# A change to a kernel

A Trainium2 kernel in Tile for eight cores. Each change is traced through the code before it is run; then its result is given, and at the end why.

## The reference

~~~python
import jax, jax.numpy as jnp
from jax import lax
import numpy as np
D_MODEL = 2048
BATCH = 1
SEQ = 256
DEPTH = 1
GRID_W = 64
D_ATTN = D_MODEL // 2
HEAD_DIM = 128
N_ATTN_HEADS = D_ATTN // HEAD_DIM
WIN_R = 8
WIN_C = 16
D_REC = D_MODEL - D_ATTN
REC_BLOCKS = 8
REC_BLOCK_W = D_REC // REC_BLOCKS
CONV_W = 4
C_RG = 8.0
D_IN_PROJ = 3 * D_ATTN + 2 * D_REC
D_FF = -(-8 * D_MODEL // (3 * 256)) * 256
D_PLE = 256
EPS = 1e-6
NEG_INF = -1e9
kernel_name = "hymba_natten_rglru_sandwich_encoder"
def rms_norm(x, g):
    x32 = x.astype(jnp.float32)
    y = x32 * lax.rsqrt(jnp.mean(x32 * x32, axis=-1, keepdims=True) + EPS)
    return (y * g.astype(jnp.float32)).astype(x.dtype)
def neighborhood_attention(q, k, v, rpb):
    B, S, H, Dh = q.shape
    rows = S // GRID_W
    kr = min(WIN_R, rows)
    cols = jnp.arange(GRID_W)
    cstart = jnp.clip(cols - WIN_C // 2, 0, GRID_W - WIN_C)
    col_ok = (cols[None, :] >= cstart[:, None]) & (cols[None, :] < cstart[:, None] + WIN_C)
    dc_idx = jnp.clip(cols[None, :] - cols[:, None] + WIN_C - 1, 0, 2 * WIN_C - 2)
    bias_col = jnp.where(col_ok[None, None], rpb.astype(jnp.float32)[:, :, dc_idx], NEG_INF)
    scale = HEAD_DIM ** -0.5
    qg = (q * scale).reshape(B, rows, GRID_W, H, Dh)
    kg = k.reshape(B, rows, GRID_W, H, Dh)
    vg = v.reshape(B, rows, GRID_W, H, Dh)
    def row_block(r):
        rstart = jnp.clip(r - kr // 2, 0, rows - kr)
        q_r = lax.dynamic_index_in_dim(qg, r, axis=1, keepdims=False)
        k_r = lax.dynamic_slice_in_dim(kg, rstart, kr, axis=1)
        v_r = lax.dynamic_slice_in_dim(vg, rstart, kr, axis=1)
        dr_idx = rstart + jnp.arange(kr) - r + WIN_R - 1
        bias = jnp.take(bias_col, dr_idx, axis=1)
        s = jnp.einsum('bqhd,bkwhd->bhkqw', q_r, k_r,
                       preferred_element_type=jnp.float32) + bias
        pr = jax.nn.softmax(s, axis=(2, 4)).astype(v.dtype)
        return jnp.einsum('bhkqw,bkwhd->bqhd', pr, v_r)
    out = lax.map(row_block, jnp.arange(rows))
    return out.transpose(1, 0, 2, 3, 4).reshape(B, S, H * Dh)
def linear_scan(a, b):
    def combine(l, r):
        return (l[0] * r[0], r[0] * l[1] + r[1])
    return lax.associative_scan(combine, (a, b), axis=1)[1]
def rglru_bidirectional(xr, conv_w, conv_b, w_a, b_a, w_i, b_i, lam):
    B, S, _ = xr.shape
    left = CONV_W // 2
    xp = jnp.pad(xr, ((0, 0), (left, CONV_W - 1 - left), (0, 0)))
    xc = conv_b + xp[:, 0:S] * conv_w[0]
    for j in range(1, CONV_W):
        xc = xc + xp[:, j:j + S] * conv_w[j]
    xb = xc.reshape(B, S, REC_BLOCKS, REC_BLOCK_W)
    r_gate = jax.nn.sigmoid(
        jnp.einsum('bsnc,zncd->zbsnd', xb, w_a).reshape(2, B, S, D_REC) + b_a[:, None, None, :])
    i_gate = jax.nn.sigmoid(
        jnp.einsum('bsnc,zncd->zbsnd', xb, w_i).reshape(2, B, S, D_REC) + b_i[:, None, None, :])
    log_a = -C_RG * r_gate.astype(jnp.float32) * jax.nn.softplus(-lam.astype(jnp.float32))[:, None, None, :]
    a = jnp.exp(log_a)
    bterm = jnp.sqrt(-jnp.expm1(2.0 * log_a)) * i_gate.astype(jnp.float32) * xc.astype(jnp.float32)[None]
    h_fwd = linear_scan(a[0], bterm[0])
    h_bwd = jnp.flip(linear_scan(jnp.flip(a[1], axis=1), jnp.flip(bterm[1], axis=1)), axis=1)
    return (h_fwd + h_bwd).astype(xr.dtype)
def setup_float32(seed: int = 0) -> dict:
    key = jax.random.key(0)
    ks = jax.random.split(key, 32)
    f32 = jnp.float32
    def nrm(k, shape, scale):
        return jax.random.normal(k, shape, f32) * scale
    def gain(k, n):
        return 1.0 + 0.02 * jax.random.normal(k, (DEPTH, n), f32)
    u = jax.random.uniform(ks[10], (DEPTH, 2, D_REC), f32, minval=0.9, maxval=0.999)
    a0 = u ** (1.0 / C_RG)
    lam = jnp.log(a0) - jnp.log1p(-a0)
    return {
        "x": nrm(ks[0], (BATCH, SEQ, D_MODEL), 1.0),
        "p": nrm(ks[1], (DEPTH, BATCH, SEQ, D_PLE), 1.0),
        "g_mix_pre": gain(ks[2], D_MODEL),
        "w_in": nrm(ks[3], (DEPTH, D_MODEL, D_IN_PROJ), D_MODEL ** -0.5),
        "rpb": nrm(ks[4], (DEPTH, N_ATTN_HEADS, 2 * WIN_R - 1, 2 * WIN_C - 1), 0.02),
        "conv_w": nrm(ks[5], (DEPTH, CONV_W, D_REC), CONV_W ** -0.5),
        "conv_b": nrm(ks[6], (DEPTH, D_REC), 0.01),
        "w_rg_a": nrm(ks[7], (DEPTH, 2, REC_BLOCKS, REC_BLOCK_W, REC_BLOCK_W), REC_BLOCK_W ** -0.5),
        "b_rg_a": nrm(ks[8], (DEPTH, 2, D_REC), 0.01),
        "w_rg_i": nrm(ks[9], (DEPTH, 2, REC_BLOCKS, REC_BLOCK_W, REC_BLOCK_W), REC_BLOCK_W ** -0.5),
        "b_rg_i": nrm(ks[11], (DEPTH, 2, D_REC), 0.01),
        "lam": lam,
        "g_attn_out": gain(ks[12], D_ATTN),
        "g_rec_out": gain(ks[13], D_REC),
        "w_out": nrm(ks[14], (DEPTH, D_ATTN + D_REC, D_MODEL), (D_ATTN + D_REC) ** -0.5),
        "g_mix_post": gain(ks[15], D_MODEL),
        "g_ffn_pre": gain(ks[16], D_MODEL),
        "w_ffn_gate": nrm(ks[17], (DEPTH, D_MODEL, D_FF), D_MODEL ** -0.5),
        "w_ffn_up": nrm(ks[18], (DEPTH, D_MODEL, D_FF), D_MODEL ** -0.5),
        "w_ffn_down": nrm(ks[19], (DEPTH, D_FF, D_MODEL), D_FF ** -0.5),
        "g_ffn_post": gain(ks[20], D_MODEL),
        "g_ple_pre": gain(ks[21], D_MODEL),
        "w_ple_gate": nrm(ks[22], (DEPTH, D_MODEL, D_MODEL), D_MODEL ** -0.5),
        "w_ple_proj": nrm(ks[23], (DEPTH, D_PLE, D_MODEL), D_PLE ** -0.5),
        "g_ple_post": gain(ks[24], D_MODEL),
    }
def reference_float32(x, p, g_mix_pre, w_in, rpb, conv_w, conv_b, w_rg_a, b_rg_a, w_rg_i, b_rg_i,
              lam, g_attn_out, g_rec_out, w_out, g_mix_post, g_ffn_pre, w_ffn_gate,
              w_ffn_up, w_ffn_down, g_ffn_post, g_ple_pre, w_ple_gate, w_ple_proj, g_ple_post):
    B, S, _ = x.shape
    h = x
    for i in range(DEPTH):
        hn = rms_norm(h, g_mix_pre[i])
        u = hn @ w_in[i]
        q, k, v, xr, yg = jnp.split(
            u, [D_ATTN, 2 * D_ATTN, 3 * D_ATTN, 3 * D_ATTN + D_REC], axis=-1)
        attn = neighborhood_attention(
            q.reshape(B, S, N_ATTN_HEADS, HEAD_DIM),
            k.reshape(B, S, N_ATTN_HEADS, HEAD_DIM),
            v.reshape(B, S, N_ATTN_HEADS, HEAD_DIM), rpb[i])
        rec = rglru_bidirectional(xr, conv_w[i], conv_b[i], w_rg_a[i], b_rg_a[i],
                                  w_rg_i[i], b_rg_i[i], lam[i]) * jax.nn.gelu(yg)
        mixed = jnp.concatenate(
            [rms_norm(attn, g_attn_out[i]), rms_norm(rec, g_rec_out[i])], axis=-1) @ w_out[i]
        h = h + rms_norm(mixed, g_mix_post[i])
        fn = rms_norm(h, g_ffn_pre[i])
        ff = (jax.nn.silu(fn @ w_ffn_gate[i]) * (fn @ w_ffn_up[i])) @ w_ffn_down[i]
        h = h + rms_norm(ff, g_ffn_post[i])
        gate = jax.nn.sigmoid(rms_norm(h, g_ple_pre[i]) @ w_ple_gate[i])
        ple = p[i] @ w_ple_proj[i]
        h = h + rms_norm(gate * ple, g_ple_post[i])
    return h
_drawn_inputs = setup_float32
def setup_float32(seed=0):
    import zlib
    import numpy as np
    out = dict(_drawn_inputs(seed))
    spreads = {}
    factors = {'rpb': 5.932,
     'b_rg_a': 31.33,
     'b_rg_i': 8.0,
     'g_attn_out': 17.079,
     'g_rec_out': 16.081,
     'g_mix_post': 3.761,
     'g_ffn_pre': 3.951,
     'g_ffn_post': 19.011,
     'g_ple_pre': 32.015,
     'g_ple_post': 25.097}
    for name, (base, spread) in spreads.items():
        noise = np.random.default_rng([zlib.crc32(name.encode()), seed]).standard_normal(out[name].shape)
        drawn = base * np.exp(spread * noise) if base else spread * noise
        out[name] = __import__('jax').numpy.asarray(drawn.astype(out[name].dtype))
    for name, factor in factors.items():
        out[name] = (out[name] * factor).astype(out[name].dtype)
    return out
def setup_inputs():
    return {k: jnp.asarray(v).astype(jnp.bfloat16) for k, v in setup_float32(0).items()}
def reference(**inputs):
    out = reference_float32(**{k: v.astype(jnp.float32) for k, v in inputs.items()})
    return jax.tree.map(lambda v: v.astype(jnp.bfloat16), out)
~~~

## The kernel

This version passes the check below. Parts that the changes do not touch are left out, as marked.

~~~python
import concourse.bass as bass
from concourse import mybir
from concourse.masks import make_identity
F32 = mybir.dt.float32
BF16 = mybir.dt.bfloat16
U16 = mybir.dt.uint16
ACT = mybir.ActivationFunctionType
ALU = mybir.AluOpType
AX = mybir.AxisListType
ALL = ("core_a", "core_b", "hbm")
EPS = 1e-6
NEG = -1e9
P = 128
D = 2048
KD = 16
FF = 704
PAD_W = 64
def input_shard_spec():
    return {
        "rpb": (None, ALL, None, None),
        "conv_w": (None, None, ALL),
        "conv_b": (None, ALL),
# ... lines 23 to 39 left out
def kernel(tc, ins, outs):
# ... lines 41 to 43 left out
    with (
# ... lines 45 to 48 left out
        tc.tile_pool(name="dram", bufs=1, space=bass.MemoryType.DRAM) as dram,
        tc.manual_schedule(),
    ):
        def pt(shape, dt, name, tag=None):
            return pers.tile(shape, dt, name=name, tag=tag or name)
        def wt(shape, dt, name, bufs=None):
            kw = {} if bufs is None else {"bufs": bufs}
            return work.tile(shape, dt, name=name, tag=name, **kw)
        def mmt(name="mm"):
            return pmm.tile([P, 512], F32, name=name, tag="mm")
        def trt(name="tr"):
            return ptr.tile([P, 1024], BF16, name=name, tag="tr")
        def smt(name="sm"):
            return ptr.tile([P, 512], F32, name=name, tag="tr")
        def after(inst, first, sync=True):
            cls = mybir.DependencyClass.Sync if sync else mybir.DependencyClass.NoSync
            tc.add_manual_dep(inst.ins, first.ins.name, mybir.DependencyInfo(cls, mybir.DependencyReason.DATA),
                              reason="order by hand")
# ... lines 67 to 70 left out
        e2 = [pt([P, 8, W2], BF16, f"e2_{t}") for t in range(2)]
        e3 = [[pt([P, 8, 3, P], BF16, f"e3_{t}{c}") for c in range(2)] for t in range(2)]
        WH = 136
# ... lines 74 to 84 left out
        ones32 = pt([P, P], F32, "ones32")
# ... lines 86 to 92 left out
        ident32 = pt([P, P], F32, "ident32")
        nc.vector.tensor_copy(ident32[:], ident[:])
        def warm_pe(n):
            wps = mmt(name="wps")
            for _ in range(n):
                nc.tensor.matmul(wps[:], ident[:], warm[:], start=True, stop=True)
        warm_pe(3)
        issued = []
        def bulk(out_, in_, gate=None, depth=3):
            d = nc.sync.dma_start(out=out_, in_=in_)
            if len(issued) >= depth:
                after(d, issued[-depth])
            if gate is not None:
                after(d, gate)
            issued.append(d)
            return d
# ... lines 109 to 117 left out
        w_rg = pt([P, 2, 2, P], BF16, "w_rg")
        nc.gpsimd.dma_start(out=pad_sb[1:8, 0:31], in_=ins["rpb"][0, 0, 4:11, :])
        rows = pt([13, P], BF16, "rows")
        for r0, src, n in (
# ... lines 122 to 128 left out
        ):
            nc.gpsimd.dma_start(out=rows[r0:r0 + n, :], in_=src)
        pad_d = dram.tile([9, PAD_W], BF16, name="pad_d")
        nc.gpsimd.dma_start(out=pad_d[:], in_=pad_sb[:])
        nc.gpsimd.dma_start(out=w_rg[:, 0], in_=ins["w_rg_a"][0, :, 0].rearrange("z c d -> c z d"))
        nc.gpsimd.dma_start(out=w_rg[:, 1], in_=ins["w_rg_i"][0, :, 0].rearrange("z c d -> c z d"))
        grow_b = pt([16, 256], BF16, "grow_b")
        for j, name in enumerate(("g_ffn_pre", "g_ple_pre")):
            nc.gpsimd.dma_start(out=grow_b[8 * j:8 * j + 8, :], in_=ins[name][0].rearrange("(i c) -> i c", i=8))
        flip = pt([P, P], BF16, "flip")
        nc.gpsimd.memset(flip[:], 0.0)
        nc.gpsimd.affine_select(
            out=flip[:], in_=flip[:], pattern=[[1, P]], compare_op=ALU.not_equal, fill=1.0,
            base=-(P - 1), channel_multiplier=1,
        )
        mask = pt([P, 64], BF16, "mask")
        nc.gpsimd.memset(mask[:], 0.0)
        for rr in range(2):
            mq = mask[64 * rr:64 * rr + 64]
            nc.gpsimd.affine_select(
                out=mq[:, 0:48], in_=mq[:, 0:48], pattern=[[1, 48]],
                compare_op=ALU.is_ge, fill=NEG, base=8 - 63, channel_multiplier=1,
            )
            nc.gpsimd.affine_select(
                out=mq[:, 16:64], in_=mq[:, 16:64], pattern=[[-1, 48]],
                compare_op=ALU.is_gt, fill=NEG, base=63 + 8 - 16, channel_multiplier=-1,
            )
        w_in = pt([P, 5, KD, P], BF16, "w_in", "wbig")
        CH = {"xr": 3, "yg": 4, "q": 0, "k": 1, "v": 2}
        w_in_v = ins["w_in"][0].rearrange("(k p) c -> p k c", p=P)
# ... lines 159 to 168 left out
        gbc = pt([P, 5, 256], BF16, "gbc")
        bulk(gbc[:, 0], ins["g_mix_post"][0:1, :].to_broadcast([P, 256]), depth=8)
        bulk(gbc[:, 3], ins["g_ffn_pre"][0:1, bass.ds(pid * 256, 256)].to_broadcast([P, 256]), depth=8)
        ssx = pt([P, 2], F32, "ssx")
        ssq = pt([P, 2, 2], F32, "ssq")
        rx = pt([P, 2], F32, "rx")
        xT = pt([P, KD, 256], BF16, "xT")
        xfT = pt([P, KD, 256], BF16, "xfT")
        xgT = pt([P, KD, 256], BF16, "xgT", "xgo")
        bcx = pt([P, 256], F32, "bcx")
        vec = pt([P, 64], F32, "vec")
        def gcol(j, k):
            o = 16 + 24 * (k % 2) + 8 * j + k // 2
            return vec[:, o:o + 1]
        gvec = vec[:, 16:64].rearrange("p (b j) -> p b j", b=2)
        for g in range(2):
            for t in range(2):
                ps = trt("xps")
                for k in range(8):
                    kk = 8 * g + k
                    nc.tensor.transpose(ps[:, P * k:P * k + P], x_sb[t][:, P * kk:P * kk + P], ident[:])
                nc.vector.tensor_copy(
                    xT[:, 8 * g:8 * g + 8, P * t:P * t + P], ps[:].rearrange("p (k q) -> p k q", k=8))
# ... lines 192 to 196 left out
            if g == 0:
                gps = trt("gps")
                gv = grow_a[:].rearrange("j (b p) -> j b p", b=2)
                for b in range(2):
                    nc.tensor.transpose(gps[:, 8 * b:8 * b + 8], gv[:, b, :], ident[0:8, 0:8])
                nc.vector.tensor_copy(gvec[:, :, 0:8], gps[:, 0:16].rearrange("p (b j) -> p b j", b=2))
            for k in range(8 * g, 8 * g + 8):
                if k % 4 == 3:
                    nc.scalar.activation(xgT[:, k], xT[:, k], ACT.Copy, scale=gcol(0, k))
                else:
                    nc.vector.tensor_scalar_mul(xgT[:, k], xT[:, k], gcol(0, k))
        def rsqrt(dst, src):
            nc.gpsimd.tensor_tensor(dst, src, nhalf[:, 0:src.shape[1]], op=ALU.pow)
        nc.vector.scalar_tensor_tensor(ssx[:], ssq[:, 0], EPS, ssq[:, 1], op0=ALU.add, op1=ALU.add)
        rsqrt(rx[:], ssx[:])
        bias = pt([P, 384], BF16, "bias")
        base = pad_d[:]
        for rr in range(2):
            src = bass.AP(tensor=base.tensor, offset=base.offset + 16 + rr * PAD_W, ap=[[1, 64], [1, 384]])
            nc.gpsimd.dma_start(out=bias[64 * rr:64 * rr + 64, :], in_=src)
        vps = trt("vps")
        nc.tensor.transpose(vps[:, 0:13], rows[:, :], ident[0:13, 0:13])
        nc.vector.tensor_copy(vec[:, 0:13], vps[:, 0:13])
        cw = vec[:, 0:4]
# ... lines 221 to 226 left out
        def proj(ps, c, b, lo=0, hi=8):
            for i in range(lo, hi):
                k = 8 * b + i
                nc.tensor.matmul(ps[:, 0:256], w_in[:, c, k, :], xgT[:, k, :],
                                 start=(b == 0 and i == 0), stop=(b == 1 and i == 7))
        def bcast(dst_ps, r):
            dg = wt([P, P], F32, "diag")
            nc.vector.tensor_scalar_mul(dg[:], ident32[:], r)
            nc.tensor.matmul(dst_ps, ones32[:], dg[:], start=True, stop=True)
        ps_xr = mmt("ps_xr")
        proj(ps_xr, 3, 0)
        bps = smt("bps")
        for t in range(2):
            bcast(bps[:, P * t:P * t + P], rx[:, t:t + 1])
        nc.vector.tensor_copy(bcx[:], bps[:, 0:256])
        cdiag = pt([P, 4, P], BF16, "cdiag")
# ... lines 243 to 251 left out
        for j in range(4):
            nc.tensor.matmul(ps_xc[:, 0:256], cdiag[:, j], xrp[:, j:j + 256], start=(j == 0), stop=(j == 3))
        xc = pt([P, 256], BF16, "xc")
        nc.scalar.activation(xc[:], ps_xc[:, 0:256], ACT.Identity, bias=cb)
# ... lines 256 to 258 left out
        nc.vector.tensor_scalar_add(lnw[:, 1], lnw[:, 0], 1.0)
        nc.vector.tensor_scalar(lnw[:, 1], lnw[:, 1], -1.0, 1e-30, op0=ALU.add, op1=ALU.add)
        nc.vector.tensor_scalar_add(lnw[:, 2], lnw[:, 2], 1e-30)
        nc.vector.reciprocal(lnw[:, 1], lnw[:, 1])
        nc.vector.tensor_mul(lnw[:, 2], lnw[:, 2], lnw[:, 1])
        nc.vector.tensor_mul(lnw[:, 2], lnw[:, 2], lnw[:, 0])
        nc.vector.tensor_scalar(lnw[:, 3], vec[:, 9:11], -1.0, 0.0, op0=ALU.mult, op1=ALU.max)
        nc.vector.tensor_add(sp[:], lnw[:, 2], lnw[:, 3])
        sp4 = pt([P, 2], F32, "sp4")
# ... lines 268 to 272 left out
        for z in range(2):
            nc.tensor.matmul(ga[:, 256 * z:256 * z + 256], w_rg[:, 0, z], xc[:], start=True, stop=True)
        for z in range(2):
            nc.tensor.matmul(gi[:, 256 * z:256 * z + 256], w_rg[:, 1, z], xc[:], start=True, stop=True)
        proj(ps_q, 0, 1, 1, 8)
        qT = pt([P, 256], BF16, "qT")
        nc.vector.scalar_tensor_tensor(qT[:], ps_q[:, 0:256], P ** -0.5, bcx[:], op0=ALU.mult, op1=ALU.mult)
        tati = pt([P, 2, 2, 256], F32, "tati")
        ta, ti = tati[:, 0], tati[:, 1]
# ... lines 282 to 293 left out
        for t in range(2):
            nc.tensor.matmul(sc[t][:, 0:256].rearrange("p (r c) -> p r c", r=4), flip[:],
                             mask[:].rearrange("p (r c) -> p r c", r=1).to_broadcast([P, 4, 64]), start=True, stop=False)
            nc.tensor.matmul(sc[t][:, 0:256], flip[:], bias[:, 128 - 128 * t:384 - 128 * t], start=False, stop=False)
        proj(ps_k, 1, 1)
        a2 = pt([P, 2, 256], F32, "a2")
        for z in range(2):
            nc.vector.tensor_mul(a2[:, z], aa[:, z], aa[:, z])
            nc.vector.scalar_tensor_tensor(th[:, z], a2[:, z], 1.0, th[:, z], op0=ALU.add, op1=ALU.mult)
        kT = pt([P, 256], BF16, "kT")
        nc.vector.tensor_mul(kT[:], ps_k[:, 0:256], bcx[:])
        nc.vector.tensor_scalar_max(th[:], th[:], 1e-34)
        pv = [mmt(f"ps_v{t}") for t in range(2)]
        def vproj(b, t):
            for i in range(8):
                k = 8 * b + i
                nc.tensor.matmul(pv[t][:, 0:P], xgT[:, k, P * t:P * t + P], w_in[:, 2, k, :],
                                 start=(k == 0), stop=(k == KD - 1))
        vproj(0, 0)
        for t in range(2):
            nc.tensor.matmul(sc[t][:, 0:256], qT[:, P * t:P * t + P], kT[:], start=False, stop=True)
        vproj(0, 1)
        vproj(1, 0)
# ... lines 317 to 321 left out
        for t in range(2):
            s = sc[t][:, 0:256]
            nc.vector.tensor_reduce(mx[:, t, 0:1], s, axis=AX.X, op=ALU.max, negate=True)
            nc.scalar.activation(pb[t][:], s, ACT.Exp, bias=mx[:, t, 0:1], accum_out=mx[:, t, 1:2])
        for z in range(2):
            nc.vector.scalar_tensor_tensor(ti[:, z], ti[:, z], 1.0, xc[:], op0=ALU.add, op1=ALU.mult)
        rs = pt([P, 2], F32, "rs")
        nc.vector.reciprocal(rs[:], mx[:, :, 1])
# ... lines 330 to 336 left out
        for kt in range(2):
            for t in range(2):
                nc.tensor.transpose(ptp[:, 256 * kt + P * t:256 * kt + P * t + P], pb[t][:, P * kt:P * kt + P], ident[:])
        nc.vector.tensor_copy(pT[:].rearrange("p a b -> p (a b)"), ptp[:, 0:512])
        proj(ps_yg, 4, 0, 4, 8)
        ao = mmt("ps_ao")
        for kt in range(2):
            nc.tensor.matmul(ao[:, 0:256], vsb[:, kt], pT[:, kt], start=(kt == 0), stop=(kt == 1))
        nc.scalar.activation(th[:], th[:], ACT.Sqrt, scale=0.25)
        hf = pt([P, 2, 256], F32, "hf")
        nc.vector.tensor_mul(ti[:, 0], ti[:, 0], th[:, 0])
        nc.gpsimd.tensor_tensor(ti[:, 1], ti[:, 1], th[:, 1], op=ALU.mult)
        sq = pt([P, 2, 256], BF16, "sq")
        pay_a = pt([P, W1], BF16, "pay_a")
        pay_r = pt([P, W1], BF16, "pay_r")
        def tok_stats(pay, sqv, name):
            st = smt(name)
            for t in range(2):
                nc.tensor.matmul(st[:, t:t + 1], sqv[:, P * t:P * t + P], ones[:], start=True, stop=True)
            return nc.vector.tensor_scalar_add(pay[:, 256:260].bitcast(F32), st[:, 0:2], EPS / 8)
        nc.scalar.activation(sq[:, 0], ao[:, 0:256], ACT.Square)
        nc.scalar.activation(pay_a[:, 0:256], ao[:, 0:256], ACT.Copy, scale=vec[:, 11:12])
        proj(ps_yg, 4, 1, 0, 2)
        nc.vector.tensor_tensor_scan(hf[:, 0], aa[:, 0], ti[:, 0], 0.0, op0=ALU.mult, op1=ALU.add)
        tok_stats(pay_a, sq[:, 0], "st_a")
        proj(ps_yg, 4, 1, 2, 8)
        sent_a = nc.vector.tensor_tensor_scan(hf[:, 1, ::-1], aa[:, 1, ::-1], ti[:, 1, ::-1], 0.0, op0=ALU.mult, op1=ALU.add)
        yg = pt([P, 256], F32, "yg")
        nc.vector.tensor_mul(yg[:], ps_yg[:, 0:256], bcx[:])
# ... lines 366 to 374 left out
        NS = 2 + 2 + 2 + 4 + 3 + 2 + 3
        with tc.collective(
            replica_groups=[list(range(8))], shared_outs=[b[:] for b in shared], sems=NS
        ) as cc:
            nsem = [0]
            def bcast_all(dst, src):
                sem = cc.sems[nsem[0]]
                nsem[0] += 1
                inc = cc.remote_dma_broadcast_einops(
                    dst.bitcast(U16), src.bitcast(U16), remote_sem=sem, repeat="R p f -> S p R f")
                cc.wait_inc(sem, inc, acquire=[dst])
            bcast_all(e1a[:], pay_a[:])
            bcast_all(e1r[:], pay_r[:])
            gps = trt("gps2")
            gv = grow_b[:].rearrange("j (b p) -> j b p", b=2)
            for b in range(2):
                nc.tensor.transpose(gps[:, 16 * b:16 * b + 16], gv[:, b, :], ident[0:16, 0:16])
            nc.vector.tensor_copy(gvec[:, :, 8:24], gps[:, 0:32].rearrange("p (b j) -> p b j", b=2))
            ra = pt([P, 2], F32, "ra")
            rr_ = pt([P, 2], F32, "rr_")
            def branch_stats(e, r):
                st = wt([P, 2], F32, "st_e1")
                nc.vector.tensor_reduce(
                    st[:], e[:, :, 256:260].bitcast(F32).rearrange("p r s -> p s r"), axis=AX.X, op=ALU.add
                )
                rsqrt(r[:], st[:])
            xf_ops = []
            for k in range(KD):
                if k == 12:
                    branch_stats(e1a, ra)
                xf_ops.append(nc.vector.tensor_scalar_mul(xfT[:, k], xT[:, k], gcol(1, k)))
            branch_stats(e1r, rr_)
            def xple(ks):
                for k in ks:
                    nc.vector.tensor_scalar_mul(xT[:, k], xT[:, k], gcol(2, k))
            gate = xf_ops[4]
            wgu = [pt([P, KD, FF], BF16, f"wgu{j}") for j in range(2)]
            CHK = ((0, 384), (384, 704))
            WV = [ins[n][0].rearrange("(k p) c -> p k c", p=P) for n in ("w_ffn_gate", "w_ffn_up")]
            for c, (lo, hi) in enumerate(CHK):
                for g in range(4):
                    for w, v in zip(wgu, WV):
                        early = c == 0 and g == 0 and w is wgu[0]
                        bulk(w[:, 4 * g:4 * g + 4, lo:hi], v[:, 4 * g:4 * g + 4, lo:hi], sent_a if early else gate)
            for j, name in ((1, "g_ffn_post"), (2, "g_ple_post")):
                bulk(gbc[:, j], ins[name][0:1, :].to_broadcast([P, 256]))
            bulk(gbc[:, 4], ins["g_ple_pre"][0:1, bass.ds(pid * 256, 256)].to_broadcast([P, 256]))
            wdn = pt([P, 8, 6, 256], BF16, "wdn", "wbig")
            wd_v = ins["w_ffn_down"][0].rearrange("(r f) c -> f r c", r=8)
# ... lines 424 to 439 left out
            h2_loc = pt([P, 2, 256], BF16, "h2_loc", "rec")
            ssh = pt([P, 2], F32, "ssh")
            rh = pt([P, 2], F32, "rh")
            bcs = pt([P, 2, P], F32, "bcs", "aa")
            rmf = pt([P, 4], F32, "rmf")
            pay2 = [pt([P, W2], BF16, f"pay2_{t}") for t in range(2)]
            pay4 = [pt([P, W2], BF16, "pay4_0"), pt([P, 2, WH], BF16, "pay4_1")]
            rt = pt([P, 4, 2, P], F32, "rt", "tati")
            for pay_ in (*pay2, pay4[0]):
                nc.gpsimd.memset(pay_[:, 262:264].bitcast(F32), EPS / 8)
            nc.gpsimd.memset(pay4[1][:, :, 134:136].bitcast(F32), EPS / 16)
            ps_o = [[mmt(f"ps_o{a}{t}") for t in range(2)] for a in range(2)]
            for a, e in ((0, e1a), (1, e1r)):
                for t in range(2):
                    for i in range(8):
                        nc.tensor.matmul(ps_o[a][t][:, 0:256], e[:, i, P * t:P * t + P], w_out[:, a, i],
                                         start=(i == 0), stop=(i == 7))
            def send_elem(m, gp, gb, res, mgt, st):
                n = m.shape[1]
                mp = wt([P, 256], BF16, "mp")[:, 0:n]
                nc.vector.tensor_mul(mp, m, gp)
                nc.vector.tensor_mul(mgt, m, gb)
                j1 = wt([P, 256], BF16, "jb")
                nc.scalar.activation(j1[:, 0:n], m, ACT.Square, scale=D ** -0.5, accum_out=st[:, 0:1])
                j2 = wt([P, 256], F32, "jf", bufs=4)
                nc.vector.tensor_tensor_reduce(
                    out=j2[:, 0:n], in0=res, in1=mgt, scale=2.0 / D, scalar=0.0, op0=ALU.mult, op1=ALU.add,
                    accum_out=st[:, 1:2])
                return mp
            def send_tr(mp):
                tp = trt("tp")
                for b in range(mp.shape[1] // P):
                    nc.tensor.transpose(tp[:, P * b:P * b + P], mp[:, P * b:P * b + P], ident[:])
                return tp
            def send_end(tp, mgt, pay, st, dst):
                n = mgt.shape[1]
                j3 = wt([P, 256], BF16, "jb")
                nc.scalar.activation(j3[:, 0:n], mgt, ACT.Square, scale=D ** -0.5, accum_out=st[:, 2:3])
                nc.vector.tensor_copy(pay[:, 0:n], tp[:, 0:n])
                bcast_all(dst, pay)
            def sums_of(pay, n):
                return pay[:, n:n + 8].bitcast(F32)
            mts = []
            for t in range(2):
                mt = wt([P, 256], F32, "jf", bufs=4)
                nc.scalar.activation(mt[:], ps_o[0][t][:, 0:256], ACT.Copy, scale=ra[:, t:t + 1])
                mts.append(mt)
            def out_elem(t):
                m = wt([P, 256], F32, "m")
                nc.vector.scalar_tensor_tensor(m[:], ps_o[1][t][:, 0:256], rr_[:, t:t + 1], mts[t][:], op0=ALU.mult, op1=ALU.add)
                return send_elem(m[:], gpp[:, 0], gbc[:, 0], x_loc[:, t], mg[:, t], sums_of(pay2[t], 256))
            def gu(ps, lhs, w, lo, hi, ks, total=16, first=0):
                for n_, k in enumerate(ks):
                    nc.tensor.matmul(ps[:, 0:hi - lo], lhs(k), w[:, k, lo:hi],
                                     start=(first + n_ == 0), stop=(first + n_ == total - 1))
            KS = list(range(KD))
            def gu2(pair, lhs, c, ks, first=0):
                lo, hi = CHK[c]
                for n_, k in enumerate(ks):
                    for w, po in zip(wgu, pair):
                        nc.tensor.matmul(po[:, 0:hi - lo], lhs(k), w[:, k, lo:hi],
                                         start=(first + n_ == 0), stop=(first + n_ == KD - 1))
            xf = [lambda k, t=t: xfT[:, k, P * t:P * t + P] for t in range(2)]
            ef = [lambda k, t=t: e2[t][:, k // 2, P * (k % 2):P * (k % 2) + P] for t in range(2)]
            mp0 = out_elem(0)
            tp0 = send_tr(mp0)
            send_end(tp0, mg[:, 0], pay2[0][:], sums_of(pay2[0], 256), e2[0][:])
            mp1 = out_elem(1)
            p1 = (mmt("p1g"), mmt("p1u"))
            gu2(p1, xf[0], 0, KS[:4])
            tp1 = send_tr(mp1)
            send_end(tp1, mg[:, 1], pay2[1][:], sums_of(pay2[1], 256), e2[1][:])
            gu2(p1, xf[0], 0, KS[4:12], 4)
            acc = pt([P, 1280], F32, "acc", "xgo")
            sums = [acc[:, 384 * j:384 * j + 384] for j in range(2)]
            c1 = [acc[:, 768 + 256 * t:1024 + 256 * t] for t in range(2)]
            xple(range(KD))
            wpg = pt([P, KD, 256], BF16, "wpg", "wog")
            wpg_v = ins["w_ple_gate"][0].rearrange("(k p) c -> p k c", p=P)
            for q in range(2):
                bulk(wpg[:, 8 * q:8 * q + 8], wpg_v[:, 8 * q:8 * q + 8])
            def sums_view(e):
                n = 256 if len(e.shape) == 3 else P
                v = e[:].rearrange("p r (h c) -> p r h c", h=1) if len(e.shape) == 3 else e[:]
                return v[:, :, :, n:n + 8].bitcast(F32).rearrange("p r h s -> p s r h")
            def recv_stats(ev, ss_old, ss_new, r_new, rm):
                st = wt([P, 4], F32, "st_e2")
                nc.vector.tensor_reduce(st[:, 0:1], ev[:, 0:4:3], axis=AX.XYZ, op=ALU.add)
                rsqrt(rm, st[:, 0:1])
                nc.vector.tensor_reduce(st[:, 1:3], ev[:, 1:3], axis=AX.XY, op=ALU.add)
                u = wt([P, 1], F32, "u")
                nc.vector.scalar_tensor_tensor(u[:], st[:, 2:3], rm, st[:, 1:2], op0=ALU.mult, op1=ALU.add)
                nc.vector.scalar_tensor_tensor(ss_new, u[:], rm, ss_old, op0=ALU.mult, op1=ALU.add)
                g = wt([P, 1], F32, "guard")
                nc.vector.tensor_scalar_max(g[:], ss_new, EPS)
                rsqrt(r_new, g[:])
            late0 = pt([P, 2, 2, 3, P], BF16, "late0", "xo0")
            late1 = pt([P, 2, FF], BF16, "late1", "xo1")
            act = [late1[:, t] for t in range(2)]
            pay3 = [[late0[:, t, c] for c in range(2)] for t in range(2)]
            for t in range(2):
                nc.gpsimd.memset(pay3[t][1][64:128, 2, :], 0.0)
            recv_stats(sums_view(e2[0]), ssx[:, 0:1], ssh[:, 0:1], rh[:, 0:1], rmf[:, 0:1])
            recv_stats(sums_view(e2[1]), ssx[:, 1:2], ssh[:, 1:2], rh[:, 1:2], rmf[:, 1:2])
            p2 = (mmt("p2g"), mmt("p2u"))
            gu2(p2, ef[0], 0, KS[:8])
            gu2(p2, ef[0], 0, KS[8:12], 8)
            gu2(p1, xf[0], 0, KS[12:], 12)
            for a_, b_ in zip(sums, p1):
                nc.scalar.copy(a_, b_[:, 0:384])
            bc = smt("ps_bc")
            for t in (1, 0):
                bcast(bc[:, P * t:P * t + P], rmf[:, t:t + 1])
            nc.scalar.copy(bcs[:, 1], bc[:, P:2 * P])
            nc.scalar.copy(bcs[:, 0], bc[:, 0:P])
            gu2(p2, ef[0], 0, KS[12:], 12)
            def form(t, cs):
                for c in cs:
                    tmp = rt[:, c % 4]
                    nc.vector.tensor_mul(tmp, e2[t][:, c, 0:256].rearrange("p (b q) -> p b q", b=2),
                                         bcs[:, t:t + 1].to_broadcast([P, 2, P]))
                    dst = xfT[:, 2 * c:2 * c + 2, P * t:P * t + P]
                    nc.vector.tensor_add(dst, dst, tmp)
            def gate_up(t, c, g, u):
                n = CHK[c][1] - CHK[c][0]
                lo, hi = CHK[c]
                sg = wt([P, 384], F32, "sg")
                nc.scalar.activation(sg[:, 0:n], g, ACT.Silu, scale=rh[:, t:t + 1])
                nc.vector.scalar_tensor_tensor(act[t][:, lo:hi], u, rh[:, t:t + 1], sg[:, 0:n], op0=ALU.mult, op1=ALU.mult)
            def act_tr(t, c):
                tp = trt("tp3")
                if c == 0:
                    av = act[t][:, 0:384].rearrange("q (p j) -> q j p", j=3)
                    for j in range(3):
                        nc.tensor.transpose(tp[:, P * j:P * j + P], av[:, j, :], ident[:])
                    nc.vector.tensor_copy(pay3[t][0].rearrange("p a b -> p (a b)"), tp[:, 0:384])
                else:
                    av = act[t][:, 384:640].rearrange("q (p j) -> q j p", j=2)
                    for j in range(2):
                        nc.tensor.transpose(tp[:, P * j:P * j + P], av[:, j, :], ident[:])
                    nc.tensor.transpose(tp[0:64, 256:384], act[t][:, 640:704], ident[:])
                    nc.vector.tensor_copy(pay3[t][1][:, 0:2].rearrange("p a b -> p (a b)"), tp[:, 0:256])
                    nc.vector.tensor_copy(pay3[t][1][0:64, 2], tp[0:64, 256:384])
                bcast_all(e3[t][c][:].rearrange("p r j q -> p r (j q)"), pay3[t][c].rearrange("p j q -> p (j q)"))
            form(1, range(8))
            q10 = (mmt("ps_g"), mmt("ps_u"))
            gu2(q10, xf[1], 0, range(12))
            for a_, b_ in zip(sums, p2):
                nc.vector.scalar_tensor_tensor(a_, b_[:, 0:384], rmf[:, 0:1], a_, op0=ALU.mult, op1=ALU.add)
            gate_up(0, 0, sums[0], sums[1])
            form(0, range(2))
            act_tr(0, 0)
            form(0, range(2, 8))
            gu2(q10, xf[1], 0, range(12, KD), 12)
            q01 = (mmt("ps_g"), mmt("ps_u"))
            gu2(q01, xf[0], 1, range(KD))
            gate_up(1, 0, q10[0][:, 0:384], q10[1][:, 0:384])
            nc.vector.tensor_mul(gpp[:, 1], gbc[:, 1], gbc[:, 4])
            pay2b = [pt([P, 256], BF16, f"pay2b{t}", tg) for t, tg in enumerate(("pay_a", "pay_r"))]
            dl = []
            for t in range(2):
                d = pt([P, 256], BF16, f"dl{t}", ("qT", "kT")[t])
                nc.vector.scalar_tensor_tensor(d[:], mg[:, t], rmf[:, t:t + 1], gbc[:, 4], op0=ALU.mult, op1=ALU.mult)
                dl.append(d)
                nc.vector.scalar_tensor_tensor(h_loc[:, t], mg[:, t], rmf[:, t:t + 1], x_loc[:, t], op0=ALU.mult, op1=ALU.add)
            act_tr(1, 0)
            q11 = (mmt("ps_g"), mmt("ps_u"))
            gu2(q11, xf[1], 1, range(8))
            gate_up(0, 1, q01[0][:, 0:320], q01[1][:, 0:320])
            act_tr(0, 1)
            gu2(q11, xf[1], 1, range(8, KD), 8)
            gate_up(1, 1, q11[0][:, 0:320], q11[1][:, 0:320])
            ssh2 = pt([P, 2], F32, "ssh2")
            rh2 = pt([P, 2], F32, "rh2")
            SEQ = [(0, r, j, P) for r in range(8) for j in range(3)]
            SEQ += [(1, r, j, P) for r in range(8) for j in range(2)] + [(1, r, 2, 64) for r in range(8)]
            def down(ps, t, lo, hi, cols=slice(0, 256)):
                for n_ in range(lo, hi):
                    c, r, j, kk = SEQ[n_]
                    nc.tensor.matmul(ps[:, 0:cols.stop - cols.start], e3[t][c][0:kk, r, j], wdn[0:kk, r, 3 * c + j, cols],
                                     start=(n_ == 0), stop=(n_ == 47))
            def resid(t):
                dst = xT[:, :, P * t:P * t + P].rearrange("p (r b) q -> p r b q", b=2)
                nc.vector.tensor_add(dst, dst, e2b[t][:, :, 0:256].rearrange("p r (b q) -> p r b q", b=2))
            ps_d = mmt("ps_d0")
            ps_dh = [mmt(f"ps_d1{h}") for h in range(2)]
            down(ps_d, 0, 0, 16)
            act_tr(1, 1)
            for t in range(2):
                tp = send_tr(dl[t])
                nc.scalar.copy(pay2b[t][:], tp[:, 0:256])
                bcast_all(e2b[t][:, :, 0:256], pay2b[t][:])
            pTt = pt([P, 2, 256], BF16, "pTt", "pT")
            pps = trt("pps")
            for t in range(2):
                pv_ = p_sb[:, t].rearrange("q (p b) -> q b p", b=2)
                for b in range(2):
                    nc.tensor.transpose(pps[:, 256 * b + P * t:256 * b + P * t + P], pv_[:, b, :], ident[:])
            nc.vector.tensor_copy(pTt[:].rearrange("p a b -> p (a b)"), pps[:, 0:512])
            down(ps_d, 0, 16, 40)
            ple = [pt([P, 256], F32, f"ple{t}", tg) for t, tg in enumerate(("yg", "y2"))]
            pl = mmt("ps_ple")
            for t in range(2):
                for b in range(2):
                    nc.tensor.matmul(pl[:, 256 * t:256 * t + 256], pTt[:, b, P * t:P * t + P], wpp[:, b],
                                     start=(b == 0), stop=(b == 1))
            for t in range(2):
                nc.scalar.mul(ple[t][:], pl[:, 256 * t:256 * t + 256], 0.5)
            down(ps_d, 0, 40, 48)
            H = [slice(P * h, P * h + P) for h in range(2)]
# ... lines 650 to 655 left out
            def elem1(h):
                return send_elem(ps_dh[h][:, 0:P], gpp[:, 1, H[h]], gbc[:, 1, H[h]], h_loc[:, 1, H[h]], fg[:, 1, H[h]],
                                 sums_of(pay4[1][:, h], P))
            def end1(tp, h):
                send_end(tp, fg[:, 1, H[h]], pay4[1][:, h], sums_of(pay4[1][:, h], P), e4[1][:, :, h])
# ... lines 661 to 667 left out
            pay6 = [pt([P, 1, 260], BF16, "pay6_0"), pt([P, 2, 132], BF16, "pay6_1")]
            nc.gpsimd.memset(pay6[0][:, :, 258:260].bitcast(F32), EPS / 8)
            nc.gpsimd.memset(pay6[1][:, :, 130:132].bitcast(F32), EPS / 16)
            e6v = [e6[0][:].rearrange("p r (h c) -> p r h c", h=1)[:, :, :, 0:260],
                   e6[1][:].rearrange("p r (h c) -> p r h c", h=2)]
            def ple_mm(ps, lhs, ks, cols=slice(0, 256), first=0):
                for n_, k in enumerate(ks):
                    nc.tensor.matmul(ps[:, 0:cols.stop - cols.start], lhs(k), wpg[:, k, cols],
                                     start=(first + n_ == 0), stop=(first + n_ == KD - 1))
            xp = [lambda k, t=t: xT[:, k, P * t:P * t + P] for t in range(2)]
            ep = [lambda k: e4[0][:, k // 2, P * (k % 2):P * (k % 2) + P], lambda k: e4[1][:, k // 2, k % 2, 0:P]]
            def ple_a(t):
                recv_stats(sums_view(e4[t]), ssh[:, t:t + 1], ssh2[:, t:t + 1], rh2[:, t:t + 1], rmf[:, 2 + t:3 + t])
                rmh = wt([P, 1], F32, "rmh")
                nc.vector.tensor_scalar_mul(rmh[:], rmf[:, 2 + t:3 + t], 0.5)
                nc.vector.scalar_tensor_tensor(h2_loc[:, t], fg[:, t], rmf[:, 2 + t:3 + t], h_loc[:, t], op0=ALU.mult, op1=ALU.add)
                bcast_all(e5[t], h2_loc[:, t])
                return rmh
            def ple_b(t, ps, rmh, h, cols):
                n = cols.stop - cols.start
                s = wt([P, 256], F32, "jf", bufs=4)[:, 0:n]
                nc.vector.scalar_tensor_tensor(s, ps[:, 0:n], rmh[:], c1[t][:, cols], op0=ALU.mult, op1=ALU.add)
                tg = wt([P, 256], F32, "jf", bufs=4)[:, 0:n]
                nc.scalar.activation(tg, s, ACT.Tanh, scale=rh2[:, t:t + 1])
                return tg
            def ple_c(t, tg, h, cols):
                n = cols.stop - cols.start
                z = wt([P, 256], F32, "m")[:, 0:n]
                nc.vector.scalar_tensor_tensor(z, tg, 1.0, ple[t][:, cols], op0=ALU.add, op1=ALU.mult)
                j4 = wt([P, 256], BF16, "jb")
                nc.scalar.activation(j4[:, 0:n], z, ACT.Square, scale=D ** -0.5,
                                     accum_out=pay6[t][:, h, n:n + 2].bitcast(F32))
                nc.vector.tensor_mul(pay6[t][:, h, 0:n], z, gbc[:, 2, cols])
                bcast_all(e6v[t][:, :, h], pay6[t][:, h])
            F = slice(0, 256)
# ... lines 703 to 705 left out
            end1(tp2, 1)
            ple_mm(pp[0], xp[0], range(4, KD), F, 4)
            nc.scalar.mul(c1[0], pp[0][:, 0:256], 0.5)
            rmh0 = ple_a(0)
            pq0 = mmt("ps_q0")
            ple_mm(pq0, ep[0], range(KD))
            ple_mm(pp[1], xp[1], range(KD))
            tg0 = ple_b(0, pq0, rmh0, 0, F)
            nc.scalar.mul(c1[1], pp[1][:, 0:256], 0.5)
            ple_c(0, tg0, 0, F)
            pq1 = [mmt(f"ps_q1{h}") for h in range(2)]
            for h in range(2):
                ple_mm(pq1[h], ep[1], range(0, KD, 2), H[h])
            rmh1 = ple_a(1)
            for h in range(2):
                ple_mm(pq1[h], ep[1], range(1, KD, 2), H[h], 8)
            tgs = [ple_b(1, pq1[h], rmh1, h, H[h]) for h in range(2)]
            for h in range(2):
                ple_c(1, tgs[h], h, H[h])
            o_all = pt([P, 2, 8, 256], BF16, "o_all", "xgo")
            for t in range(2):
                n = 256 // e6v[t].shape[2]
                st = wt([P, 1], F32, "st_e6")
                nc.vector.tensor_reduce(st[:], e6v[t][:, :, :, n:n + 4].bitcast(F32), axis=AX.XYZ, op=ALU.add)
                rz = wt([P, 1], F32, "rz")
                rsqrt(rz[:], st[:])
                o = o_all[:, t].rearrange("p r (h c) -> p r h c", c=n)
# ... lines 733 to 742 left out
~~~

## The check

Each version is built for the chip and then run in the instruction-level simulator with its race detector on. The run must end, and the outputs must be finite and agree with the reference within bounds. A version can fail by a data race, a semaphore race, a deadlock, NaN or inf, wrong values, a read of memory that it has not written, or a refusal by the build. The simulator fills memory that was never written with NaN and refuses most reads of bytes that still belong to an earlier tile. Tile gives a tile its slot at its first write; tiles of one tag take their slots in the order in which the code first writes them, while other ready work may be reordered; a deadlock over slots is found when the kernel is built.

## Change 1, to the kernel above

~~~diff
--- before.py
+++ after.py
@@ -522,11 +522,13 @@
                 n = 256 if len(e.shape) == 3 else P
                 v = e[:].rearrange("p r (h c) -> p r h c", h=1) if len(e.shape) == 3 else e[:]
                 return v[:, :, :, n:n + 8].bitcast(F32).rearrange("p r h s -> p s r h")
-            def recv_stats(ev, ss_old, ss_new, r_new, rm):
+            def recv_stats(ev, ss_old, ss_new, r_new, rm, early=None):
                 st = wt([P, 4], F32, "st_e2")
                 nc.vector.tensor_reduce(st[:, 0:1], ev[:, 0:4:3], axis=AX.XYZ, op=ALU.add)
                 rsqrt(rm, st[:, 0:1])
                 nc.vector.tensor_reduce(st[:, 1:3], ev[:, 1:3], axis=AX.XY, op=ALU.add)
+                if early is not None:
+                    early()
                 u = wt([P, 1], F32, "u")
                 nc.vector.scalar_tensor_tensor(u[:], st[:, 2:3], rm, st[:, 1:2], op0=ALU.mult, op1=ALU.add)
                 nc.vector.scalar_tensor_tensor(ss_new, u[:], rm, ss_old, op0=ALU.mult, op1=ALU.add)
@@ -539,27 +541,34 @@
             pay3 = [[late0[:, t, c] for c in range(2)] for t in range(2)]
             for t in range(2):
                 nc.gpsimd.memset(pay3[t][1][64:128, 2, :], 0.0)
-            recv_stats(sums_view(e2[0]), ssx[:, 0:1], ssh[:, 0:1], rh[:, 0:1], rmf[:, 0:1])
-            recv_stats(sums_view(e2[1]), ssx[:, 1:2], ssh[:, 1:2], rh[:, 1:2], rmf[:, 1:2])
+            bc = [smt("ps_bc") for t in range(2)]
+            dgs = {}
+            def bcast_rm(t):
+                def make():
+                    dgs[t] = wt([P, P], F32, "diag")
+                    nc.vector.tensor_scalar_mul(dgs[t][:], ident32[:], rmf[:, t:t + 1])
+                return make
+            def bcast_end(t):
+                nc.tensor.matmul(bc[t][:, 0:P], ones32[:], dgs[t][:], start=True, stop=True)
+                nc.scalar.copy(bcs[:, t], bc[t][:, 0:P])
+            for t in range(2):
+                recv_stats(sums_view(e2[t]), ssx[:, t:t + 1], ssh[:, t:t + 1], rh[:, t:t + 1], rmf[:, t:t + 1], bcast_rm(t))
             p2 = (mmt("p2g"), mmt("p2u"))
-            gu2(p2, ef[0], 0, KS[:8])
-            gu2(p2, ef[0], 0, KS[8:12], 8)
+            gu2(p2, ef[0], 0, KS[:9])
+            bcast_end(1)
+            bcast_end(0)
+            gu2(p2, ef[0], 0, KS[9:12], 9)
             gu2(p1, xf[0], 0, KS[12:], 12)
             for a_, b_ in zip(sums, p1):
                 nc.scalar.copy(a_, b_[:, 0:384])
-            bc = smt("ps_bc")
-            for t in (1, 0):
-                bcast(bc[:, P * t:P * t + P], rmf[:, t:t + 1])
-            nc.scalar.copy(bcs[:, 1], bc[:, P:2 * P])
-            nc.scalar.copy(bcs[:, 0], bc[:, 0:P])
             gu2(p2, ef[0], 0, KS[12:], 12)
-            def form(t, cs):
+            def form(t, cs, eng=nc.vector, o=0):
                 for c in cs:
-                    tmp = rt[:, c % 4]
-                    nc.vector.tensor_mul(tmp, e2[t][:, c, 0:256].rearrange("p (b q) -> p b q", b=2),
-                                         bcs[:, t:t + 1].to_broadcast([P, 2, P]))
+                    tmp = rt[:, o + c % 2]
+                    eng.tensor_tensor(tmp, e2[t][:, c, 0:256].rearrange("p (b q) -> p b q", b=2),
+                                      bcs[:, t:t + 1].to_broadcast([P, 2, P]), op=ALU.mult)
                     dst = xfT[:, 2 * c:2 * c + 2, P * t:P * t + P]
-                    nc.vector.tensor_add(dst, dst, tmp)
+                    eng.tensor_tensor(dst, dst, tmp, op=ALU.add)
             def gate_up(t, c, g, u):
                 n = CHK[c][1] - CHK[c][0]
                 lo, hi = CHK[c]
@@ -581,16 +590,20 @@
                     nc.vector.tensor_copy(pay3[t][1][:, 0:2].rearrange("p a b -> p (a b)"), tp[:, 0:256])
                     nc.vector.tensor_copy(pay3[t][1][0:64, 2], tp[0:64, 256:384])
                 bcast_all(e3[t][c][:].rearrange("p r j q -> p r (j q)"), pay3[t][c].rearrange("p j q -> p (j q)"))
-            form(1, range(8))
+            form(1, range(5))
+            form(0, (6, 7), nc.gpsimd, 2)
             q10 = (mmt("ps_g"), mmt("ps_u"))
-            gu2(q10, xf[1], 0, range(12))
+            gu2(q10, xf[1], 0, range(10))
             for a_, b_ in zip(sums, p2):
                 nc.vector.scalar_tensor_tensor(a_, b_[:, 0:384], rmf[:, 0:1], a_, op0=ALU.mult, op1=ALU.add)
+            form(1, range(5, 7))
             gate_up(0, 0, sums[0], sums[1])
-            form(0, range(2))
+            form(1, range(7, 8))
+            gu2(q10, xf[1], 0, range(10, 14), 10)
+            form(0, range(1))
             act_tr(0, 0)
-            form(0, range(2, 8))
-            gu2(q10, xf[1], 0, range(12, KD), 12)
+            form(0, range(1, 6))
+            gu2(q10, xf[1], 0, range(14, KD), 14)
             q01 = (mmt("ps_g"), mmt("ps_u"))
             gu2(q01, xf[0], 1, range(KD))
             gate_up(1, 0, q10[0][:, 0:384], q10[1][:, 0:384])
~~~

### Trace

1. The hunks, in order.
   - `recv_stats` gains `early=None`, called after the second reduce.
   - The two `recv_stats` calls become a loop passing `bcast_rm(t)`. That writes a "diag" tile per t. The single `ps_bc` tile becomes `bc[0]`, `bc[1]` (tag "tr").
   - The p2 matmuls are split 9 / 3 / 4 instead of 8 / 4 / 4. `bcast_end(1)`, `bcast_end(0)` sit after the first nine; the old broadcast block is removed.
   - `form` takes an engine and an offset into `rt`, and uses two slots per engine.
   - The `form` calls are redistributed: c = 6, 7 for t = 0 go to GpSimd, and q10 is split 10 / 4 / 2.

2. Signature. `ple_a` still calls `recv_stats` with five arguments, so `early` is None there and nothing changes. In the loop, `ssx[:, t:t+1]`, `ssh`, `rh`, `rmf[:, t:t+1]` with t = 0, 1 reproduce the old literal slices.

3. Is rmf ready when `early()` reads it? `rsqrt(rm, st[:, 0:1])` writes `rmf[:, t]` on GpSimd. Then VectorE does the second reduce, then `tensor_scalar_mul(dgs[t][:], ident32[:], rmf[:, t:t + 1])`. The write precedes the read in the code and the dependency crosses engines, so Tile puts a wait there. `u` also reads rm, afterwards. The closure binds t as `bcast_rm`'s own argument, so late binding does not bite: `dgs[0]` and `dgs[1]` are separate.

4. Two diag tiles live at once. Formerly each diag was written and consumed before the next. Now VectorE writes `dgs[0]`, then `dgs[1]`; TensorE reads `dgs[1]` first, then `dgs[0]`. With two or more buffers both are held and nothing blocks. With a single buffer, the write of `dgs[1]` would wait for the matmul on `dgs[0]`, which sits behind the matmul on `dgs[1]` on TensorE: a cycle. The `work` pool's default count is on left-out lines 45 to 48. The printed lines show only that "jf" overrides it with `bufs=4`. No printed line settles it; it remains a risk, not a finding.

5. PSUM slots for `bc`. Both tiles are created in order 0, 1, but a slot is taken at first write: `bc[1]`, then `bc[0]`. Each is [128, 512] F32, 2048 bytes, one bank. `bc[1]` is read by `nc.scalar.copy(bcs[:, t], bc[t][:, 0:P])` right after its matmul, before anything in the code depends on `bc[0]`. Even one "tr" slot would proceed: the second matmul waits for the first copy, and that copy waits only for the first matmul and bcs's slot. The earlier `tp1` was consumed by `send_end`'s copy. Separate tiles also occupy separate banks while live, so no bank is read by ScalarE while TensorE writes it, unless Tile has ordered the reuse.

6. bcs. Shapes: `bcs[:, t]` is [128, 128], source `bc[t][:, 0:128]` likewise. It takes tag "aa", whose previous user was last read by the scans before the payload sends. Every column of bcs for both t is written before the first `form`. Closed.

7. Cycle through the queues? TensorE: p2 k = 0..8, bc[1], bc[0], p2 k = 9..11, p1 k = 12..15, p2 k = 12..15. bc[1] needs the stats of e2[1]; that payload was sent in the code before `recv_stats`, from TensorE work ahead of p2. ScalarE: the two bcs copies, then the `sums` copies from p1. p1's last matmuls follow the bc matmuls on TensorE, the same direction. VectorE: both stats, then `form(1, range(5))`. All edges point forward in the code.

8. Accumulation flags. p2: first = 0, 9, 12 for ranges of 9, 3, 4; start only at k = 0, stop where 12 + 3 = 15. p1's last call is unchanged at 12..15. q10: first = 0 (10 trips, k 0..9), 10 (k 10..13), 14 (k 14, 15); stop at 14 + 1 = 15. Each k appears once. The groups for p1, p2, bc are in different banks, so start on one does not clear another's bits: the Trainium skill, on PSUM, limits the clearing to the bank holding the output.

9. Does q10 read formed data? `form(t, cs)` for c updates k = 2c, 2c+1. `form(1, range(5))` covers k 0..9, exactly the first q10 range. `form(1, range(5, 7))` covers k 10..13 and is coded before the second. `form(1, range(7, 8))` covers 14, 15 and precedes the last. Union for t = 1: 0..7, each once.

10. t = 0: GpSimd 6, 7; VectorE 0, then 1..5. Union 0..7, each once, so nothing is added twice. q01 reads all k of `xf[0]` after all of them in the code. Could the GpSimd update come too early for p1, which must see the unformed xfT? `gu2(p1, xf[0], 0, KS[12:], 12)` reads k = 12..15, t = 0, precisely the elements c = 6, 7 overwrite. It stands earlier in the code, so the overwrite gets a wait on those TensorE reads. p1's k 0..11 are earlier still.

11. Sharing of rt. VectorE uses o = 0: `rt[:, 0]`, `rt[:, 1]`. GpSimd: c = 6 gives 2 + 0, c = 7 gives 2 + 1. Disjoint, inside [4]. xfT: VectorE's t = 0 range stops at k = 11, GpSimd owns k 12..15; t = 1 is the other 128 columns. VectorE reuses `rt[:, 0]` at c = 2 after its own add at c = 0, ordered on the tile. rt's slot "tati" was last used before the payloads that made e2, and GpSimd also waits on bcs[0], which derives from e2.

12. GpSimd legality. Operands: rt F32, e2 bf16, bcs F32 with a step-0 dim, xfT bf16; all SBUF, none in PSUM, all starting at partition 0. `nc.gpsimd.tensor_tensor(ti[:, 1], ti[:, 1], th[:, 1], op=ALU.mult)` uses the same form. The Trainium skill says the GpSimd elementwise path computes in fp32 apart from all-integer adds; it names no bar on mixed dtypes. The add of c reads tmp from the same 16 partitions per core, so the warning about partitions written by another Q7 core does not reach it.

13. VectorE and TensorE after the hunk. VectorE: form(1, 0..4), sums updates (need p2's stop), form(1, 5..6), gate_up, form(1, 7), form(0, 0), the pay3 copy. TensorE: q10 0..9, q10 10..13, transposes (need gate_up), q10 14..15. gate_up waits for Silu, which needs only sums and rh. No back edge. q10's bank claims come at the same place as before relative to p1 and p2, whose readers (`sums`) do not depend on q10.

14. Weighing. No printed line breaks an order, index or flag. The riskiest new access is GpSimd overwriting xfT k 12..15; the earlier p1 call, tracked as a read before that write, closes it. What remains is the two live diag tiles against an unseen buffer count, which would show as a slot deadlock at build only if it were one. The forecast is a pass.

Verdict before the run: it passes the check (chance of passing: 82 in 100).

### Result

The version passed the check.

## Why change 1 passed

A near version gave wrong values:

~~~text
AssertionError: relative error 3.576262e-01 > 2e-2
assert 0.3576261974129807 < 0.02
~~~

From that version to this one:

~~~diff
--- before.py
+++ after.py
@@ -594,5 +594,5 @@
             form(0, (6, 7), nc.gpsimd, 2)
             q10 = (mmt("ps_g"), mmt("ps_u"))
-            gu2(q10, xf[1], 0, range(14))
+            gu2(q10, xf[1], 0, range(10))
             for a_, b_ in zip(sums, p2):
                 nc.vector.scalar_tensor_tensor(a_, b_[:, 0:384], rmf[:, 0:1], a_, op0=ALU.mult, op1=ALU.add)
@@ -600,4 +600,5 @@
             gate_up(0, 0, sums[0], sums[1])
             form(1, range(7, 8))
+            gu2(q10, xf[1], 0, range(10, 14), 10)
             form(0, range(1))
             act_tr(0, 0)
~~~

The change formed `xfT` later and in pieces, so q10's matmuls had to be cut at the same places. `form(1, cs)` updates k = 2c and 2c+1 in place with `eng.tensor_tensor(dst, dst, tmp, op=ALU.add)`, and `gu2(q10, xf[1], 0, ...)` reads those k. Tile orders accesses as the code writes them: a read coded before an update is given the old bytes, and the update then waits for it.

After `form(1, range(5))` only k 0 to 9 are formed, and `gu2(q10, xf[1], 0, range(10))` reads exactly those. `form(1, range(5, 7))` adds k 10 to 13, and only then does `gu2(q10, xf[1], 0, range(10, 14), 10)` read them. k 14 and 15 follow `form(1, range(7, 8))`.

The near version had `range(14)` in the early call. Its matmuls for k = 10 to 13 therefore read `xfT` without the e2 term of token tile 1. Nothing races and every byte is written, so the only sign is a numeric one: "relative error 3.576262e-01 > 2e-2". The two versions differ only in these q10 ranges, which ties the message to them. The rule comes from the code's order and Tile's tracking of dependencies.

The trace in hindsight. The forecast was right. Step 9 decided it, matching the formed c to the k that each q10 call reads; step 10 did the same for the GpSimd update against p1's k 12 to 15. Step 4 rested on the left-out pool lines for the buffer count of "diag"; the result shows that the build found no slot deadlock there. Steps 6 and 11 named the old users of tags "aa" and "tati", partly on lines left out; the pass agrees with them. Whether the mixed-dtype GpSimd operands of step 12 behave alike on the chip was not run.

To carry over. When an in-place update is split and moved among its consumers, list for each matmul range which indices are already updated in code order, since Tile faithfully serves a too-early read the old value without any race.
